# A change to a kernel

A Trainium2 kernel in Tile for eight cores. Each change is traced through the code before it is run; then its result is given, and at the end why.

## The inputs

From the reference program:

~~~python
D_MODEL = 1024
BATCH = 1
SEQ = 256
DEPTH = 2
D_MIX = D_MODEL
GMLP_HEADS = 8
FNET_GROUPS = 8
GMLP_WIDTH = D_MIX // 2
FNET_WIDTH = D_MIX - GMLP_WIDTH
GMLP_HEAD_DIM = GMLP_WIDTH // GMLP_HEADS
FNET_GROUP_DIM = FNET_WIDTH // FNET_GROUPS
CHUNK = 128
IN_COLS = 2 * GMLP_WIDTH + FNET_WIDTH
PEER_HEADS = 8
PEER_KEYS = 128
PEER_EXPERTS = PEER_KEYS * PEER_KEYS
PEER_TOPK = 16
PEER_QDIM = 256
PEER_HALF = PEER_QDIM // 2
PEER_BLOCK = 128
N_MOD = 6
EPS = 1e-6
kernel_name = 'hybrid_gmlp_fnet_peer_adaln'
_drawn_inputs = setup_float32
def setup_float32(seed: int = 0) -> dict:
    key = jax.random.key(0)
    ks = jax.random.split(key, 22)
    def nrm(k, shape, scale):
        return jax.random.normal(k, shape, jnp.float32) * scale
    L, D = DEPTH, D_MODEL
    return {
        'x': nrm(ks[0], (BATCH, SEQ, D), 1.0),
        'c': nrm(ks[1], (BATCH, D), 1.0),
        'mod_w': nrm(ks[2], (L, D, N_MOD * D), D ** -0.5),
        'mod_b': nrm(ks[3], (L, N_MOD * D), 0.02),
        'norm1_g': 1.0 + nrm(ks[4], (L, D), 0.02),
        'w_in': nrm(ks[5], (L, D, IN_COLS), D ** -0.5),
        'gmlp_ws': nrm(ks[6], (L, GMLP_HEADS, CHUNK, CHUNK), CHUNK ** -0.5),
        'gmlp_bs': 1.0 + nrm(ks[7], (L, GMLP_HEADS, CHUNK), 0.02),
        'fnet_w': nrm(ks[8], (L, FNET_GROUPS, FNET_GROUP_DIM, FNET_GROUP_DIM), FNET_GROUP_DIM ** -0.5),
        'fnet_b': nrm(ks[9], (L, FNET_GROUPS, FNET_GROUP_DIM), 0.02),
        'gain_a': 1.0 + nrm(ks[10], (L, GMLP_WIDTH), 0.02),
        'gain_b': 1.0 + nrm(ks[11], (L, FNET_WIDTH), 0.02),
        'w_out': nrm(ks[12], (L, D_MIX, D), D_MIX ** -0.5),
        'norm2_g': 1.0 + nrm(ks[13], (L, D), 0.02),
        'peer_wq': nrm(ks[14], (L, D, PEER_HEADS * PEER_QDIM), D ** -0.5),
        'peer_k1': nrm(ks[15], (L, PEER_HEADS, PEER_KEYS, PEER_HALF), PEER_HALF ** -0.5),
        'peer_k2': nrm(ks[16], (L, PEER_HEADS, PEER_KEYS, PEER_HALF), PEER_HALF ** -0.5),
        'peer_u': nrm(ks[17], (L, PEER_EXPERTS, D), D ** -0.5),
        'peer_v': nrm(ks[18], (L, PEER_EXPERTS, D), PEER_HEADS ** -0.5),
        'final_g': 1.0 + nrm(ks[19], (D,), 0.02),
    }
def setup_float32(seed=0):
    import zlib
    import numpy as np
    out = dict(_drawn_inputs(seed))
    spreads = {}
    factors = {'gmlp_bs': 12.944,
     'gain_a': 10.27,
     'gain_b': 9.858,
     'final_g': 22.987,
     'fnet_b': 2.849,
     'norm2_g': 13.752}
    for name, (base, spread) in spreads.items():
        noise = np.random.default_rng([zlib.crc32(name.encode()), seed]).standard_normal(out[name].shape)
        drawn = base * np.exp(spread * noise) if base else spread * noise
        out[name] = __import__('jax').numpy.asarray(drawn.astype(out[name].dtype))
    for name, factor in factors.items():
        out[name] = (out[name] * factor).astype(out[name].dtype)
    return out
def setup_inputs():
    return {k: jnp.asarray(v).astype(jnp.bfloat16) for k, v in setup_float32(0).items()}
~~~

## The kernel

This version passes the check below.

~~~python
import math
import numpy as np
from concourse import mybir
import concourse.bass as bass
AF = mybir.ActivationFunctionType
OP = mybir.AluOpType
AX = mybir.AxisListType
BF = mybir.dt.bfloat16
F16 = mybir.dt.float16
F32 = mybir.dt.float32
U16 = mybir.dt.uint16
I32 = mybir.dt.int32
G8 = [list(range(8))]
EPS = 1e-6
def input_shard_spec():
    A = ("core_a", "core_b", "hbm")
    return {
        "gmlp_ws": (None, A, None, None),
        "gmlp_bs": (None, A, None),
        "fnet_w": (None, A, None, None),
        "fnet_b": (None, A, None),
        "peer_wq": (None, None, A),
        "peer_k1": (None, A, None, None),
        "peer_k2": (None, A, None, None),
        "peer_u": (None, A, None),
        "peer_v": (None, A, None),
    }
def _constants():
    s = np.arange(256)
    ang = 2 * np.pi * np.outer(s, s) / 256.0
    cs = (np.cos(ang) / 16.0).reshape(2, 128, 256).transpose(1, 0, 2).reshape(128, 512)
    sn = (-np.sin(ang) / 16.0).reshape(2, 128, 256).transpose(1, 0, 2).reshape(128, 512)
    d = np.arange(64)
    a2 = 2 * np.pi * np.outer(d, d) / 64.0
    cd = np.zeros((128, 128))
    cd[:64, :64] = np.cos(a2) / 8.0
    cd[:64, 64:] = np.sin(a2) / 8.0
    iota = np.tile(127 - np.arange(128)[None], (128, 1))
    half = np.arange(128) // 64
    mask = (half[:, None] == half[None, :]).astype(np.float64)
    ident = np.eye(128)
    return np.concatenate([ident, iota, mask, cd, cs, sn], axis=1).astype(np.float16)
BLOCKS = ((0, 2, 16), (2, 8, 5), (8, 16, 1))
NCAND = sum((a1 - a0) * nb for a0, a1, nb in BLOCKS)
def _tags():
    keys = np.tile(127 - np.arange(128), 2)
    pairs = np.concatenate([(255 - (16 * np.arange(a0, a1)[:, None] + np.arange(nb)[None])).ravel()
                            for a0, a1, nb in BLOCKS])
    return np.tile(np.concatenate([keys, pairs])[None], (128, 1)).astype(np.int32)
def kernel(tc, ins, outs):
    nc = tc.nc
    V, S, P, T, SY = nc.vector, nc.scalar, nc.gpsimd, nc.tensor, nc.sync
    E = mybir.EngineType
    cdram = nc.inline_tensor(_constants(), name="kconst")
    tdram = nc.inline_tensor(_tags(), name="ktags")
    SYNC = mybir.DependencyInfo(mybir.DependencyClass.Sync, mybir.DependencyReason.DATA)
    import contextlib
    with contextlib.ExitStack() as es:
        cp = es.enter_context(tc.sbuf_pool(name="cp", bufs=1))
        wk = es.enter_context(tc.sbuf_pool(name="wk", bufs=1))
        stg = es.enter_context(tc.sbuf_pool(name="stg", bufs=8))
        uvp = es.enter_context(tc.sbuf_pool(name="uvp", bufs=16))
        pt = es.enter_context(tc.psum_pool(name="pt", bufs=2))
        pm = es.enter_context(tc.psum_pool(name="pm", bufs=4))
        po = es.enter_context(tc.psum_pool(name="po", bufs=2))
        es.enter_context(tc.manual_schedule(engines={E.PE, E.Activation, E.DVE, E.SP}))
        def ps(shape, dt=F32, tag="m"):
            pool = {"t": pt, "m": pm, "o": po}[tag]
            return pool.tile(shape, dt, name="ps_" + tag, tag=tag)
        def coll(dst, src, pat, kind):
            with tc.collective(replica_groups=G8, shared_outs=[dst], sems=1) as cc:
                (r,) = cc.sems
                inc = cc.remote_dma_broadcast_einops(dst, src, remote_sem=r, **{kind: pat})
                cc.wait_inc(r, inc, acquire=[dst])
        def warm(n):
            pw = ps([128, 512], F32, "m")
            for _ in range(n):
                T.matmul(pw[:], dmw[:, 0:128], dmw[:], start=True, stop=True)
        paced = []
        def bulk(dst, src, depth=3, after=None):
            d = SY.dma_start(dst, src)
            if after is not None:
                tc.add_manual_dep(d.ins, after.ins.name, SYNC, reason="leave the queues to an exchange")
            if len(paced) >= depth:
                tc.add_manual_dep(d.ins, paced[-depth].ins.name, SYNC, reason="pace weight loads")
            paced.append(d)
        crow = cp.tile([8, 128], BF, name="crow")
        S.dma_start(crow[:], ins["c"][0].rearrange("(c p) -> c p", p=128))
        pida = S.partition_id()
        kc = cp.tile([128, 1536], F16, name="kc")
        SY.dma_start(kc[:, 0:512], cdram[:, 0:512])
        xin = wk.tile([128, 2, 1024], BF, name="xin", tag="at")
        for j in range(2):
            SY.dma_start(xin[:, j, :], ins["x"][0, 128 * j:128 * j + 128, :])
        pid = SY.partition_id()
        dmw = cp.tile([128, 512], BF, name="dmw")
        V.memset(dmw[:], 1.0)
        dmy = cp.tile([128, 4], F32, name="dmy")
        V.memset(dmy[:], 1.0)
        def table(func):
            S.activation(dmy[:, 0:1], dmy[:, 1:2], func)
        mw = [ins["mod_w"][l].rearrange("(c p) n -> p c n", p=128) for l in range(2)]
        wma = wk.tile([128, 8, 256], BF, name="wma", tag="gr", bufs=2)
        S.dma_start(wma[:], mw[0][:, :, bass.ds(pida * 256, 256)])
        table(AF.Gelu)
        id16, iota16, mask16 = kc[:, 0:128], kc[:, 128:256], kc[:, 256:384]
        rev16 = kc[:, 240:256]
        cd16 = kc[0:64, 384:512]
        csn = kc[:, 512:1536].rearrange("p (q c s) -> p q c s", q=2, c=2)
        rowa = cp.tile([18, 128], BF, name="rowa")
        rowb = cp.tile([42, 128], BF, name="rowb")
        rowc = cp.tile([10, 128], BF, name="rowc")
        P.memset(rowb[:], 0.0)
        P.dma_start(rowa[0:16, :], ins["norm1_g"][:].rearrange("l (c p) -> (l c) p", p=128))
        P.dma_start(rowb[0:16, :], ins["norm2_g"][:].rearrange("l (c p) -> (l c) p", p=128))
        P.dma_start(rowb[16:32, 0:64], ins["gain_a"][:].rearrange("l (c p) -> (l c) p", p=64))
        P.dma_start(rowb[16:32, 64:128], ins["gain_b"][:].rearrange("l (c p) -> (l c) p", p=64))
        P.dma_start(rowb[32:40, :], ins["final_g"][:].rearrange("(c p) -> c p", p=128))
        P.dma_start(rowb[40:42, 64:128], ins["fnet_b"][:].rearrange("l o p -> (l o) p"))
        tags = cp.tile([128, 256 + NCAND], I32, name="tags")
        SY.dma_start(rowa[16:18, :], ins["mod_b"][0, bass.ds(pid * 256, 256)].rearrange("(m p) -> m p", p=128))
        win, wsr, k1r, k2r, fwr, bsr, wq, wout = {}, {}, {}, {}, {}, {}, {}, {}
        def load_win(l, q):
            return SY.dma_start(win[l][:, :, q * 64:(q + 1) * 64],
                                ins["w_in"][l].rearrange("(c p) n -> p c n", p=128)[:, :, bass.ds(pid * 64 + q * 512, 64)])
        def load_small(l):
            win[l] = wk.tile([128, 8, 192], BF, name="win", tag="win")
            for q in (2, 1, 0) if l else (2, 1):
                load_win(l, q)
                if q == 2:
                    fwr[l] = cp.tile([64, 64], BF, name=f"fwr{l}")
                    SY.dma_start(fwr[l][:], ins["fnet_w"][l, 0])
                    if not l:
                        SY.dma_start(kc[:, 512:1536], cdram[:, 512:1536])
            k1r[l] = cp.tile([128, 128], BF, name=f"k1r{l}")
            k2r[l] = cp.tile([128, 128], BF, name=f"k2r{l}")
            wsr[l] = cp.tile([128, 128], BF, name=f"wsr{l}")
            SY.dma_start(wsr[l][:], ins["gmlp_ws"][l, 0])
            bsr[l] = cp.tile([1, 128], BF, name=f"bsr{l}")
            SY.dma_start(bsr[l][:], ins["gmlp_bs"][l])
        def load_k(l):
            SY.dma_start(k1r[l][:], ins["peer_k1"][l, 0])
            SY.dma_start(k2r[l][:], ins["peer_k2"][l, 0])
        def load_q(l):
            wq[l] = wk.tile([128, 8, 256], BF, name="wq", tag="wq")
            for h in range(2):
                bulk(wq[l][:, 4 * h:4 * h + 4, :],
                     ins["peer_wq"][l, 512 * h:512 * h + 512, :].rearrange("(c p) n -> p c n", p=128))
        def load_wout(l):
            wout[l] = wk.tile([128, 8, 1024], BF, name="wout", tag="wout")
            for c in range(0, 1024, 256):
                for h in range(2):
                    bulk(wout[l][64 * h:64 * h + 64, :, c:c + 256],
                         ins["w_out"][l, 512 * h:512 * h + 512, c:c + 256].rearrange("(r p) d -> p r d", p=64), 3 + (l == 0))
        rawu, vv = {}, {}
        def load_u(l, e0=0, e1=16, after=None):
            for e in range(e0, e1):
                raw = stg.tile([128, 1024], BF, name="stg", tag="stg")
                bulk(raw[:], ins["peer_u"][l, e * 128:(e + 1) * 128, :], 3, after if e == e0 else None)
                rawu.setdefault(l, []).append(raw)
        def load_v(l, e0=0, e1=16):
            for e in range(e0, e1):
                t = uvp.tile([128, 1024], BF, name="vv", tag="vv")
                bulk(t[:], ins["peer_v"][l, e * 128:(e + 1) * 128, :])
                vv.setdefault(l, []).append(t)
        wmb = {0: [], 1: []}
        def load_mod_b(l, tags_, after=None):
            for h in range(2):
                t = wk.tile([128, 4, 512], BF, name="wmb", tag=tags_[h], bufs=2)
                for q in range(2):
                    bulk(t[:, 2 * q:2 * q + 2], mw[l][:, 4 * h + 2 * q:4 * h + 2 * q + 2, bass.ds(pid * 512 + 2048, 512)],
                         4 - l, None if h or q else after)
                wmb[l].append(t)
        def load_mod_a1():
            t = wk.tile([128, 8, 256], BF, name="wq", tag="wq")
            for h in range(2):
                bulk(t[:, 4 * h:4 * h + 4], mw[1][:, 4 * h:4 * h + 4, bass.ds(pid * 256, 256)])
            return t
        load_small(0)
        xown = cp.tile([32, 1024], BF, name="xown")
        for j in range(2):
            SY.dma_start(xown[16 * j:16 * j + 16, :], ins["x"][0, bass.ds(pid * 16 + 128 * j, 16), :])
        eps = cp.tile([128, 1], F32, name="eps")
        V.memset(eps[:], EPS)
        onb = cp.tile([128, 128], BF, name="onb")
        V.memset(onb[:], 1.0)
        mhalf = cp.tile([128, 2], F32, name="mhalf")
        V.memset(mhalf[:], -0.5)
        idb = cp.tile([128, 128], BF, name="idb")
        V.tensor_copy(idb[:], id16)
        mkb = cp.tile([128, 128], BF, name="mkb")
        V.tensor_copy(mkb[:], mask16)
        iox = cp.tile([128, 128, 8], BF, name="iox")
        warm(4)
        prc = ps([128, 8], BF, "t")
        T.transpose(prc[:], crow[:], idb[0:8, 0:8])
        ccol = cp.tile([128, 8], F32, name="ccol")
        V.tensor_copy(ccol[:], prc[:])
        th = cp.tile([128, 8], F32, name="th")
        S.activation(th[:], ccol[:], AF.Tanh, scale=0.5)
        V.tensor_scalar(th[:], th[:], 0.5, 0.5, OP.mult, OP.add)
        V.tensor_tensor(th[:], th[:], ccol[:], OP.mult)
        sc2 = cp.tile([128, 8, 2], BF, name="sc2")
        V.tensor_copy(sc2[:, :, 0], th[:])
        V.tensor_tensor(sc2[:, :, 1], th[:], sc2[:, :, 0], OP.subtract)
        modlast = []
        def do_mod(name, n, lhs, bias):
            pmod = ps([128, n, 2], F32, "t")
            for m in range(n):
                for k in range(8):
                    T.matmul(pmod[:, m, :], lhs(k, m), sc2[:, k, :], start=(k == 0), stop=(k == 7))
            mo = cp.tile([128, n], F32, name="mo" + name)
            V.tensor_tensor(mo[:], pmod[:, :, 0], bias, OP.add)
            last = V.tensor_tensor(mo[:], mo[:], pmod[:, :, 1], OP.add)
            ma = cp.tile([128, 8, n], F32, name="ma" + name)
            modlast.append(last)
            coll(ma[:], mo[:], "R p f -> S p R f", "repeat")
            return ma[:].rearrange("p r m -> p (r m)")
        def scale1(name, m, g):
            a = cp.tile([128, 8], F32, name=name)
            V.scalar_tensor_tensor(a[:], m, 1.0, g, OP.add, OP.mult)
            return a[:]
        ssq = cp.tile([128, 2], F32, name="ssq")
        junk = wk.tile([128, 2, 1024], BF, name="junk", tag="w", bufs=2)
        r0 = cp.tile([128, 2], F32, name="r0")
        def rstd(dst, src, scale):
            V.tensor_scalar(dst, src, scale, EPS, OP.mult, OP.add)
            P.tensor_tensor(dst, dst, mhalf[:, 0:dst.shape[1]], OP.pow)
        xn = wk.tile([128, 2, 1024], F16, name="xn", tag="gs", bufs=2)
        def x_norm(j):
            S.activation(junk[:, j, :], xin[:, j, :], AF.Square, accum_out=ssq[:, j:j + 1])
            rstd(r0[:, j:j + 1], ssq[:, j:j + 1], 1.0 / 1024)
            return lambda: V.tensor_scalar(xn[:, j, :], xin[:, j, :], r0[:, j:j + 1], None, OP.mult)
        wsT, kT, wfc, uT, prep = {}, {}, {}, {}, {}
        def prep_small(l):
            pmx = ps([64, 2, 64], F32, "t")
            for q in range(2):
                T.matmul(pmx[:, q, :], cd16[:, q * 64:(q + 1) * 64], fwr[l][:], start=True, stop=True)
            mx = cp.tile([64, 128], F16, name=f"mx{l}")
            V.tensor_copy(mx[:], pmx[:].rearrange("p q e -> p (q e)"))
            wfT = wk.tile([64, 8, 128], BF, name="wfT")
            prep[l] = (wfT, mx)
            def half(g):
                pw = ps([64, 4, 128], BF, "t")
                for k in range(4):
                    T.transpose(pw[:, k, :], win[l][:, 4 * g + k, 128:192], idb[:])
                return lambda: (V.tensor_copy if g else S.copy)(wfT[:, 4 * g:4 * g + 4], pw[:])
            return half
        def prep_w1(l):
            p1 = ps([128, 128], BF, "t")
            T.transpose(p1[:], wsr[l][:], idb[:])
            w1 = cp.tile([128, 128], BF, name=f"w1{l}")
            V.tensor_copy(w1[:], p1[:])
            wsT[l] = w1[:]
        def prep_small2(l):
            wfT, mx = prep[l]
            wfc[l] = cp.tile([128, 8, 128], F16, name=f"wfc{l}")
            for g in range(2):
                pf = ps([128, 4, 128], F32, "m")
                for k in range(4):
                    T.matmul(pf[:, k, :], wfT[:, g * 4 + k, :], mx[:], start=True, stop=True)
                (V.tensor_copy if g and not l else S.copy)(wfc[l][:, g * 4:g * 4 + 4, :], pf[:])
        def prep_k(l):
            p2 = ps([128, 2, 128], BF, "t")
            for i, src in enumerate((k1r[l], k2r[l])):
                T.transpose(p2[:, i, :], src[:], idb[:])
            w2 = cp.tile([128, 2, 128], BF, name=f"w2{l}")
            V.tensor_copy(w2[:], p2[:])
            kT[l] = (w2[:, 0, :], w2[:, 1, :])
        pend = []
        def u_turn(l, n, tag="t"):
            lst = uT.setdefault(l, [])
            for e in range(len(lst), min(16, len(lst) + n)):
                pu = ps([128, 8, 128], BF, tag)
                for c in range(8):
                    T.transpose(pu[:, c, :], rawu[l][e][:, c * 128:(c + 1) * 128], idb[:])
                lst.append(uvp.tile([128, 8, 128], BF, name="uT", tag="uT"))
                pend.append((lst[-1], pu))
        def u_out(engines):
            for e in engines:
                if pend:
                    t, pu = pend.pop(0)
                    (S.copy if e == "a" else V.tensor_copy)(t[:], pu[:])
        def prep_u(l, n, engines="a"):
            for i in range(n):
                u_turn(l, 1)
                u_out(engines[i % len(engines)])
        def bc(ap, n):
            return ap.unsqueeze(2).to_broadcast([128, 8, n])
        def bct(ap):
            return ap.unsqueeze(1).to_broadcast([128, 8, ap.shape[1]])
        def token_rms(scale, lhs, src, act):
            n = src.shape[2]
            sq = wk.tile([128, 8, 32], BF, name="sq", tag="sq")
            if act:
                for c in range(0, 8, 8 * 16 // n):
                    c1 = c + 8 * 16 // n
                    S.activation(sq[:, c:c1, 0:n], src[:, c:c1], AF.Square)
            else:
                V.tensor_tensor(sq[:, :, 0:n], src, src, OP.mult)
            pss = ps([128, n], F32, "m")
            for c in range(8):
                T.matmul(pss[:], lhs, sq[:, c, 0:n], start=(c == 0), stop=(c == 7))
            rr = wk.tile([128, 32], F32, name="rr", tag="rr", bufs=2)
            S.activation(rr[:, 0:n], pss[:], AF.Abs_reciprocal_sqrt, bias=eps[:], scale=scale)
            return rr[:, 0:n]
        xT = cp.tile([128, 8, 32], F32, name="xT")
        hlast = []
        def norm_mod(hg, a, b, t0, n):
            xv = xT[:, :, t0:t0 + n]
            xa = wk.tile([128, 8, 32], F32, name="xa", tag="xa")
            P.tensor_tensor(xa[:, :, 0:n], xv, bc(a, n), OP.mult)
            rr = token_rms(1.0 / 1024, onb[:], xv, True)
            table(AF.Gelu)
            V.tensor_tensor(xa[:, :, 0:n], xa[:, :, 0:n], bct(rr), OP.mult)
            h = wk.tile([128, 8, 32], F16, name="hown", tag="hown", bufs=2)
            hlast.append(V.tensor_tensor(h[:, :, 0:n], xa[:, :, 0:n], bc(b, n), OP.add))
            coll(hg, h[:, :, 0:n], "R p c t -> S p c R t", "repeat")
        def residual(pout, g, t0=0, n=32, c0=0, nc_=8):
            tmp = wk.tile([128, 8, 32], F32, name="rtmp", tag="rtmp", bufs=2)
            xv = xT[:, c0:c0 + nc_, t0:t0 + n]
            V.tensor_tensor(tmp[:, 0:nc_, 0:n], pout, g.unsqueeze(2).to_broadcast([128, nc_, n]), OP.mult)
            V.tensor_tensor(xv, xv, tmp[:, 0:nc_, 0:n], OP.add)
        def mixer(l, hc, hall, g1, turns, late_mod=None):
            uG = wk.tile([64, 256], F32, name="uG", tag="uG")
            vG = wk.tile([128, 2, 64], F32, name="vG", tag="vG")
            fF = wk.tile([128, 2, 128], F16, name="fF", tag="fF")
            vN = wk.tile([128, 2, 64], F16, name="vN", tag="vN")
            st = wk.tile([128, 2, 6], F32, name="st", tag="st")
            ag = wk.tile([128, 2, 2], F32, name="ag", tag="ag")
            rv = wk.tile([128, 2], F32, name="rv", tag="rv")
            yT = wk.tile([128, 256], F16, name="yT", tag="yT")
            def ychunks(p0, j0, nj):
                return yT[p0:p0 + 64, :].rearrange("p (s j i) -> p j s i", s=8, j=2)[:, j0:j0 + nj]
            def schunks(ap, nj):
                return ap.rearrange("p (j s i) -> p j s i", j=nj, s=8)
            def z(js, gate, late_prep=None):
                j0, nj = js[0], len(js)
                sl = slice(j0, j0 + nj)
                c0, c1 = 128 * j0, 128 * (j0 + nj)
                pv = [ps([128, 64], F32, "m") for j in js]
                ks = (0, 1, 5, 2, 6, 3, 4, 7)
                for k in ks:
                    for j in js:
                        T.matmul(pv[j - j0][:], hc(k, j), win[l][:, k, 64:128], start=(k == ks[0]), stop=(k == ks[-1]))
                for j in js:
                    S.activation(vG[:, j], pv[j - j0][:], AF.Gelu)
                for j in js:
                    V.bn_stats(st[:, j, :], vG[:, j, :])
                for j in js:
                    V.bn_aggr(ag[:, j, :], st[:, j, :])
                rstd(rv[:, sl], ag[:, sl, 1], 1.0)
                def z_u():
                    pu = ps([64, 128 * nj], F32, "m")
                    for k in range(8):
                        T.matmul(pu[:], win[l][:, k, 0:64], hall(k) if nj == 2 else hc(k, j0), start=(k == 0), stop=(k == 7))
                    S.activation(uG[:, c0:c1], pu[:], AF.Gelu)
                def z_f():
                    pf = ps([128, nj, 128], F32, "m")
                    for j in js:
                        for k in range(8):
                            T.matmul(pf[:, j - j0, :], hc(k, j), wfc[l][:, k, :], start=(k == 0), stop=(k == 7))
                    S.copy(fF[:, sl], pf[:])
                if late_prep and nj == 2:
                    late_prep()
                    z_u()
                    z_f()
                elif late_prep:
                    z_u()
                    late_prep()
                    z_f()
                else:
                    z_f()
                    z_u()
                for j in js:
                    V.tensor_scalar(vN[:, j, :], vG[:, j, :], ag[:, j, 0:1], rv[:, j:j + 1], OP.subtract, OP.mult)
                if not gate:
                    return
                if late_prep:
                    spatial()
                    fourier()
                else:
                    fourier()
                    spatial()
            def spatial():
                pa = ps([64, 256], F32, "m")
                for j in range(2):
                    o = pa[:, 128 * j:128 * j + 128]
                    T.matmul(o, onb[0:1, 0:64], bsr[l][:], start=True, stop=False)
                    T.matmul(o, vN[:, j, :], wsT[l], start=False, stop=True)
                V.tensor_tensor(ychunks(0, 0, 2), schunks(pa[:], 2), schunks(uG[:], 2), OP.mult)
            def fourier():
                pb = ps([128, 256], F32, "m")
                i = 0
                for ch in range(2):
                    for q in range(2):
                        T.matmul(pb[64:128, :], fF[:, ch, q * 64:(q + 1) * 64], csn[:, q, ch, :], start=(i == 0), stop=(i == 3))
                        i += 1
                S.activation(ychunks(64, 0, 2), schunks(pb[64:128, :], 2), AF.Identity, bias=fb[l])
                table(AF.Abs_reciprocal_sqrt)
            def rest():
                yr = wk.tile([128, 8, 32], F16, name="yr", tag="yr")
                coll(yr[:], yT[:].rearrange("p (s t) -> p s t", s=8), "R p S t -> S p R t", "rearrange")
                if late_mod:
                    late_mod()
                if turns[0]:
                    u_turn(l, 2, "o")
                    u_out("vva")
                    u_turn(l, 1)
                else:
                    warm(5)
                yg = wk.tile([128, 8, 32], F32, name="yg", tag="yg")
                P.tensor_tensor(yg[:], yr[:], bc(gain[l], 32), OP.mult)
                rr = token_rms(1.0 / 512, mkb[:], yr[:], False)
                yn = wk.tile([128, 8, 32], F16, name="yn", tag="yn")
                V.tensor_tensor(yn[:], yg[:], bct(rr), OP.mult)
                if turns[0]:
                    u_turn(l, 1)
                    u_turn(l, 1, "o")
                    u_out("avav")
                else:
                    warm(3)
                    u_out("av")
                for h in range(2):
                    pw = ps([128, 4, 32], F32, "m")
                    for c in range(4):
                        for r in range(8):
                            d0 = (4 * h + c) * 128
                            T.matmul(pw[:, c, :], wout[l][:, r, d0:d0 + 128], yn[:, r, :], start=(r == 0), stop=(r == 7))
                    residual(pw[:], g1()[:, 4 * h:4 * h + 4], 0, 32, 4 * h, 4)
                u_turn(l, turns[1])
                warm(4 - 2 * turns[1])
            return z, rest
        def peer(l, a2, b2, g2, fill, plan, turned, mid=()):
            hg = wk.tile([128, 8, 8, 32], F16, name="hg", tag="hg")
            norm_mod(hg[:], a2, b2, 0, 32)
            def hc(k, j):
                return hg[:, k, :, 16 * j:16 * j + 16]
            def hall(k):
                return hg[:, k].rearrange("p r t -> p (r t)")
            u_out("va")
            fill(1)
            pk, qTs = [], []
            def scores(j, a):
                T.matmul(pk[j][:, a, :], qTs[j][:, a], kT[l][a], start=True, stop=True)
            for j in range(2):
                pq = ps([128, 2, 128], F32, "m")
                for a in range(2):
                    for k in range(8):
                        T.matmul(pq[:, a, :], wq[l][:, k, a * 128:(a + 1) * 128], hc(k, j), start=(k == 0), stop=(k == 7))
                    if j and not a:
                        scores(0, 0)
                        scores(0, 1)
                qT = wk.tile([128, 2, 128], F16, name="qT", tag="qT", bufs=2)
                (S.copy if j else V.tensor_copy)(qT[:], pq[:])
                qTs.append(qT)
                pk.append(ps([128, 2, 128], F32, "o"))
            at = wk.tile([128, 16, 256], BF, name="at", tag="at")
            def dense(g):
                prep_u(l, turned[g] - len(uT[l]))
                pa = ps([128, 2, 256], F32, "m")
                for i in range(2):
                    for k in range(8):
                        T.matmul(pa[:, i, :], uT[l][2 * g + i][:, k, :], hall(k), start=(k == 0), stop=(k == 7))
                S.activation(at[:, 2 * g:2 * g + 2, :], pa[:], AF.Gelu)
            d = {}
            lists = {}
            def top16(dst, src, tmp, n):
                for q in range(n):
                    V.max(dst[q][:, 0:8], src[q])
                for q in range(n):
                    V.match_replace(tmp[q], dst[q][:, 0:8], src[q], -3.0e38)
                for q in range(n):
                    V.max(dst[q][:, 8:16], tmp[q])
            def low(ap):
                return ap.bitcast(U16).rearrange("p (k two) -> p k two", two=2)[:, :, 0]
            sel = {}
            def select_a(j):
                key = wk.tile([128, 2, 128], F32, name="key", tag="key", bufs=2)
                V.scalar_tensor_tensor(key[:].rearrange("p a n -> p (a n)").bitcast(I32),
                                       pk[j][:].rearrange("p a n -> p (a n)").bitcast(I32),
                                       -128, tags[:, 0:256], OP.bitwise_and, OP.bitwise_or)
                tmp = wk.tile([128, 2, 128], F32, name="tkt", tag="tkt", bufs=2)
                v12 = wk.tile([128, 2, 16], F32, name="v12", tag="v12", bufs=2)
                top16([v12[:, a, :] for a in range(2)], [key[:, a, :] for a in range(2)], [tmp[:, a, :] for a in range(2)], 2)
                sel[j] = v12
            def select_b(j):
                v12 = sel[j]
                cand = wk.tile([128, NCAND], F32, name="cand", tag="cand", bufs=2)
                n0 = 0
                for a0, a1, nb in BLOCKS:
                    n1 = n0 + (a1 - a0) * nb
                    V.tensor_tensor(cand[:, n0:n1].rearrange("p (a b) -> p a b", b=nb),
                                    v12[:, 0, a0:a1].unsqueeze(2).to_broadcast([128, a1 - a0, nb]),
                                    v12[:, 1, 0:nb].unsqueeze(1).to_broadcast([128, a1 - a0, nb]), OP.add)
                    n0 = n1
                i12 = wk.tile([128, 2, 16], U16, name="i12", tag="i12", bufs=2)
                V.tensor_scalar(i12[:].rearrange("p a k -> p (a k)"), low(v12[:].rearrange("p a k -> p (a k)")), 127, None,
                                OP.bitwise_and)
                V.scalar_tensor_tensor(cand[:].bitcast(I32), cand[:].bitcast(I32), -256, tags[:, 256:], OP.bitwise_and,
                                       OP.bitwise_or)
                sc = wk.tile([128, 16], F32, name="sc", tag="sc", bufs=2)
                ctmp = wk.tile([128, NCAND], F32, name="ctmp", tag="ctmp", bufs=2)
                top16([sc], [cand[:]], [ctmp[:]], 1)
                mh = wk.tile([128, 1], F32, name="mh", tag="mh", bufs=2)
                V.tensor_scalar(mh[:], sc[:, 0:1], -0.5, None, OP.mult)
                sel[j] = (sc, mh)
                ab = wk.tile([128, 2, 16], U16, name="ab", tag="ab", bufs=2)
                V.tensor_scalar(ab[:, 0, :], low(sc[:]), 4, 15, OP.logical_shift_right, OP.bitwise_and)
                V.tensor_scalar(ab[:, 1, :], low(sc[:]), 15, None, OP.bitwise_and)
                eq = wk.tile([128, 2, 16, 16], BF, name="eq", tag="eq", bufs=2)
                V.tensor_tensor(eq[:].rearrange("p h k a -> p (h k) a"),
                                ab[:].rearrange("p h k -> p (h k)").unsqueeze(2).to_broadcast([128, 32, 16]),
                                rev16.unsqueeze(1).to_broadcast([128, 32, 16]), OP.is_equal)
                pr2 = wk.tile([128, 2, 16, 16], BF, name="pr2", tag="pr2", bufs=2)
                V.tensor_tensor(pr2[:], eq[:], i12[:].unsqueeze(2).to_broadcast([128, 2, 16, 16]), OP.mult)
                lst = wk.tile([128, 48], BF, name="lst", tag="lst", bufs=2)
                with nc.allow_low_precision(reason="one-hot sum of integers below 128 is exact"):
                    V.reduce_sum(lst[:, 0:32].rearrange("p (h k) -> p h k", h=2), pr2[:], axis=AX.X)
                lists[j] = lst
            def tanh(j):
                sc, mh = sel[j]
                d[j] = wk.tile([128, 2, 16], F32, name="d", tag="d", bufs=2)
                S.activation(d[j][:, 0, :], sc[:], AF.Tanh, bias=mh[:], scale=0.5)
            def weights(j):
                lst = lists[j]
                den = wk.tile([128, 1], F32, name="den", tag="den", bufs=2)
                V.tensor_scalar(d[j][:, 1, :], d[j][:, 0, :], -1.0, 1.0, OP.mult, OP.add)
                V.reciprocal(d[j][:, 1, :], d[j][:, 1, :])
                V.scalar_tensor_tensor(d[j][:, 0, :], d[j][:, 0, :], 1.0, d[j][:, 1, :], OP.add, OP.mult, accum_out=den[:])
                V.reciprocal(den[:], den[:])
                V.tensor_scalar(lst[:, 32:48], d[j][:, 0, :], den[:], None, OP.mult)
                lr = wk.tile([16, 3, 8, 16], BF, name="lr", tag="lr", bufs=2)
                coll(lr[:], lst[:].rearrange("p (q k) -> p q k", q=3), "R (S i) q k -> S i q R k", "rearrange")
                lists[j] = lr
            lts = {}
            def columns(j):
                plt = ps([128, 3, 16], BF, "t")
                for q in range(3):
                    T.transpose(plt[:, q, :], lists[j][:, q].rearrange("i r k -> i (r k)"), idb[0:16, 0:16])
                lts[j] = wk.tile([128, 3, 16], BF, name="lt", tag="lt", bufs=2)
                S.copy(lts[j][:], plt[:])
            grs, ohs, gss = {}, {}, {}
            def onehots(j, h):
                def ltb(q):
                    return lts[j][:, q, 8 * h:8 * h + 8].unsqueeze(1).to_broadcast([128, 128, 8])
                o1 = wk.tile([128, 128, 8], BF, name="o1", tag="o1", bufs=4)
                V.tensor_tensor(o1[:], iox[:], ltb(0), OP.is_equal)
                o2 = wk.tile([128, 128, 8], BF, name="o2", tag="o2", bufs=2)
                V.tensor_tensor(o2[:], iox[:], ltb(1), OP.is_equal)
                V.tensor_tensor(o1[:], o1[:], ltb(2), OP.mult)
                ohs[j, h] = (o1, o2)
            def gates(j, h):
                o1, o2 = ohs[j, h]
                if h == 0:
                    gss[j] = wk.tile([128, 128, 16], BF, name="gs", tag="gs", bufs=2)
                gs = gss[j]
                for g in range(2):
                    pg = ps([128, 4, 128], F32, "m")
                    for i in range(4):
                        t = 4 * g + i
                        T.matmul(pg[:, i, :], o2[:, :, t], o1[:, :, t], start=True, stop=True)
                    S.copy(gs[:, :, 8 * h + 4 * g:8 * h + 4 * g + 4].rearrange("p e t -> p t e"), pg[:])
                if h == 1:
                    gr = wk.tile([128, 8, 16, 16], BF, name="gr", tag="gr", bufs=2)
                    coll(gr[:].rearrange("p r e t -> p r (e t)"), gs[:].rearrange("p (s e) t -> p s (e t)", s=8),
                         "R p S f -> S p R f", "rearrange")
                    grs[j] = gr
            ws = {}
            def weigh(j):
                w = wk.tile([128, 16, 8, 16], BF, name="w", tag="w", bufs=2)
                av = at[:].rearrange("p e (r j t) -> p j e r t", j=2, t=16)[:, j]
                gv = grs[j][:].rearrange("p r e t -> p e r t")
                for e in range(0, 16, 4):
                    V.tensor_tensor(w[:, e:e + 4], gv[:, e:e + 4], av[:, e:e + 4], OP.mult)
                ws[j] = w
            sds, rcs, paccs = {}, {}, {}
            def values(j, c):
                if c == 0:
                    sds[j] = wk.tile([128, 8, 8, 16], BF, name="sd", tag="sd", bufs=2)
                sd = sds[j]
                if c % 4 == 0:
                    paccs[j] = ps([128, 4, 128], F32, "o")
                pacc = paccs[j] if c < 7 else ps([128, 1, 128], F32, "m")
                cc = c % 4 if c < 7 else 0
                for e in range(16):
                    T.matmul(pacc[:, cc, :], vv[l][e][:, c * 128:(c + 1) * 128],
                             ws[j][:, e].rearrange("p r t -> p (r t)"), start=(e == 0), stop=(e == 15))
                c0 = {3: 0, 6: 4, 7: 7}.get(c)
                if c0 is not None:
                    (V.tensor_copy if c == 7 else S.copy)(sd[:, :, c0:c + 1, :],
                                                          pacc[:, 0:c + 1 - c0].rearrange("p c (s t) -> p s c t", t=16))
            def reduce_out(j):
                rcs[j] = wk.tile([128, 8, 128], BF, name="rc", tag="rc", bufs=2)
                coll(rcs[j][:], sds[j][:].rearrange("p s c t -> p s (c t)"), "R p S f -> S p R f", "rearrange")
            def add_out(j):
                psum = ps([128, 128], F32, "m")
                for r in range(8):
                    T.matmul(psum[:], idb[:], rcs[j][:, r, :], start=(r == 0), stop=(r == 7))
                residual(psum[:].rearrange("p (c t) -> p c t", t=16), g2(), 16 * j, 16)
            select_a(0)
            select_b(0)
            steps = {"d": dense, "s": lambda j: [scores(j, a) for a in range(2)], "a": select_a, "b": select_b, "e": tanh, "w": weights, "c": columns, "o": lambda n: onehots(n // 2, n % 2),
                     "g": lambda n: gates(n // 2, n % 2), "W": weigh, "V": lambda n: values(n // 10, n % 10), "R": reduce_out,
                     "A": add_out, "F": fill, "M": lambda n: mid[n](), "T": lambda n: table(AF.Abs_reciprocal_sqrt)}
            for step in plan.split():
                steps[step[0]](int(step[1:]))
        warm(8)
        xn0 = x_norm(0)
        xn0()
        xn1 = x_norm(1)
        pra = ps([128, 18], BF, "t")
        T.transpose(pra[:], rowa[:], idb[0:18, 0:18])
        cola = cp.tile([128, 18], F32, name="cola")
        V.tensor_copy(cola[:], pra[:])
        n1g = {l: cola[:, 8 * l:8 + 8 * l] for l in range(2)}
        mA = do_mod("a", 2, lambda k, m: wma[:, k, m * 128:(m + 1) * 128], cola[:, 16:18])
        ioc = P.tensor_copy(iox[:], iota16.unsqueeze(2).to_broadcast([128, 128, 8]))
        tc.add_manual_dep(ioc.ins, modlast[0].ins.name, SYNC, reason="leave the engine to the norms")
        w0 = load_win(0, 0)
        tc.add_manual_dep(w0.ins, modlast[0].ins.name, SYNC, reason="leave the queues to an exchange")
        load_mod_b(0, ("w", "gs"), modlast[0])
        SY.dma_start(rowc[0:4, :], ins["mod_b"][0, bass.ds(pid * 512 + 2048, 512)].rearrange("(m p) -> m p", p=128))
        SY.dma_start(rowc[4:6, :], ins["mod_b"][1, bass.ds(pid * 256, 256)].rearrange("(m p) -> m p", p=128))
        SY.dma_start(rowc[6:10, :], ins["mod_b"][1, bass.ds(pid * 512 + 2048, 512)].rearrange("(m p) -> m p", p=128))
        load_wout(0)
        load_k(0)
        load_u(0, 0, 3)
        load_q(0)
        bulk(tags[:], tdram[:, :])
        load_u(0, 3, 5)
        xn1()
        pxT = [ps([128, 4, 256], F16, "m"), ps([128, 1, 256], F16, "o"), ps([128, 3, 256], F16, "m")]
        def px(c):
            return pxT[0][:, c] if c < 4 else pxT[1][:, 0] if c == 4 else pxT[2][:, c - 5]
        for j in range(2):
            for c in (0, 5, 1, 6, 2, 7, 3, 4):
                T.transpose(px(c)[:, j * 128:(j + 1) * 128], xn[:, j, c * 128:(c + 1) * 128], id16)
            if j:
                half1 = half(1)
            else:
                half = prep_small(0)
                half(0)()
        warm(5)
        a10 = scale1("a10", mA[:, 8:16], n1g[0])
        hT0 = wk.tile([128, 8, 256], F16, name="hT0", tag="hg")
        for c in range(8):
            if c < 5:
                V.tensor_scalar(hT0[:, c, :], px(c), a10[:, c:c + 1], mA[:, c:c + 1], OP.mult, OP.add)
            else:
                S.activation(hT0[:, c, :], px(c), AF.Identity, bias=mA[:, c:c + 1], scale=a10[:, c:c + 1])
        half1()
        colb = cp.tile([128, 42], F32, name="colb")
        colc = cp.tile([128, 10], F32, name="colc")
        def prep_0():
            prep_w1(0)
            prep_small2(0)
            prb = ps([128, 42], BF, "t")
            T.transpose(prb[:], rowb[:], idb[0:42, 0:42])
            V.tensor_copy(colb[:], prb[:])
        n2g = {l: colb[:, 8 * l:8 + 8 * l] for l in range(2)}
        gain = {l: colb[:, 16 + 8 * l:24 + 8 * l] for l in range(2)}
        fg = colb[:, 32:40]
        fb = {l: colb[64:128, 40 + l:41 + l] for l in range(2)}
        mods = {}
        def mod_g(l, bias):
            m = do_mod(f"b{l}", 4, lambda k, m: wmb[l][k // 4][:, k % 4, m * 128:(m + 1) * 128], bias)
            mods[l] = dict(g1=m[:, 0:8], b2=m[:, 8:16], g2=m[:, 24:32], s2=m[:, 16:24])
        def mod_b():
            prr = ps([128, 10], BF, "t")
            T.transpose(prr[:], rowc[:], idb[0:10, 0:10])
            V.tensor_copy(colc[:], prr[:])
            mod_g(0, colc[:, 0:4])
            pxo = ps([128, 8, 32], BF, "t")
            for c in range(8):
                T.transpose(pxo[:, c, :], xown[:, c * 128:(c + 1) * 128], idb[0:32, 0:32])
            V.tensor_copy(xT[:], pxo[:])
        wma1 = []
        def loads_1():
            load_mod_b(1, ("gs", "gs"))
        def loads_1b():
            load_q(1)
            load_wout(1)
        def mod_1c():
            mod_g(1, colc[:, 6:10])
        def mod_1():
            mods["a1"] = do_mod("a1", 2, lambda k, m: wma1[0][:, k, m * 128:(m + 1) * 128], colc[:, 4:6])
        def mod_1b():
            mods["a11"] = scale1("a11", mods["a1"][:, 8:16], n1g[1])
        def prep_1():
            half = prep_small(1)
            for g in range(2):
                half(g)()
        def prep_1b():
            prep_w1(1)
            prep_small2(1)
        z, rest = mixer(0, lambda k, j: hT0[:, k, 128 * j:128 * j + 128], lambda k: hT0[:, k, :],
                        lambda: mods[0]["g1"], (0, 0), mod_b)
        z((0, 1), True, prep_0)
        rest()
        def fill0(i):
            if i == 1:
                load_u(0, 5, 8, hlast[-1])
                load_v(0, 0, 4)
                load_u(0, 8, 16)
                load_v(0, 4, 16)
                load_small(1)
                load_k(1)
                u_turn(0, 2)
                warm(4)
                u_turn(0, 1, "o")
                u_out("vav")
                warm(3)
                prep_k(0)
                wma1.append(load_mod_a1())
                load_u(1, 0, 8)
            else:
                u_turn(1, 1)
        h1 = []
        def h1_early():
            h1.append(wk.tile([128, 2, 8, 8, 16], F16, name="hg", tag="hg"))
            norm_mod(h1[0][:, 0], mods["a11"], mods["a1"][:, 0:8], 0, 16)
        mix1 = []
        def z_early():
            mix1.extend(mixer(1, lambda k, j: h1[0][:, j, k].rearrange("p r i -> p (r i)"), None, lambda: mods[1]["g1"], (2, 1)))
            def late():
                prep_1b()
                mod_1c()
                table(AF.Abs_reciprocal_sqrt)
            mix1[0]((0,), False, late)
        ofs, oalls = [], []
        ob = wk.tile([64, 1024], BF, name="ob", tag="ob")
        def final_norm(j):
            xv = xT[:, :, 16 * j:16 * j + 16]
            of = wk.tile([128, 8, 16], BF, name="of", tag="of", bufs=2)
            V.tensor_tensor(of[:], xv, bc(fg, 16), OP.mult)
            sq = wk.tile([128, 8, 32], BF, name="sq", tag="sq")
            S.activation(sq[:, :, 0:16], xv, AF.Square)
            ofs.append((of, sq))
        def final_out(j):
            of, sq = ofs[j]
            p0, p1 = 32 * j, 32 * j + 16
            pss = ps([64, 1], F32, "m")
            for c in range(8):
                T.matmul(pss[p0:p1, :], sq[:, c, 0:16], onb[:, 0:1], start=(c == 0), stop=(c == 7))
            rr = wk.tile([64, 1], F32, name="rrf", tag="rrf", bufs=2)
            S.activation(rr[p0:p1, :], pss[p0:p1, :], AF.Abs_reciprocal_sqrt, bias=eps[p0:p1, :], scale=1.0 / 1024)
            pf = [ps([64, 4, 128], BF, "t") for _ in range(2)]
            for c in range(8):
                T.transpose(pf[c // 4][p0:p1, c % 4, :], of[:, c, :], idb[:])
            S.activation(ob[p0:p1, 0:512], pf[0][p0:p1].rearrange("p c d -> p (c d)"), AF.Copy, scale=rr[p0:p1, :])
            if j:
                V.tensor_scalar(ob[p0:p1, 512:1024], pf[1][p0:p1].rearrange("p c d -> p (c d)"), rr[p0:p1, :], None, OP.mult)
            else:
                S.activation(ob[p0:p1, 512:1024], pf[1][p0:p1].rearrange("p c d -> p (c d)"), AF.Copy, scale=rr[p0:p1, :])
            if not j:
                oalls.append(wk.tile([64, 8, 1024], BF, name="oall", tag="wout"))
            oall = oalls[0][p0:p1]
            coll(oall, ob[p0:p1, :], "R p f -> S p R f", "repeat")
            SY.dma_start(outs[0][0, 128 * j:128 * j + 128, :].rearrange("(r p) d -> p r d", p=16), oall)
        a20 = scale1("a20", mods[0]["s2"], n2g[0])
        peer(0, a20, mods[0]["b2"], lambda: mods[0]["g2"], fill0,
             "d0 s1 e0 w0 d1 a1 b1 d2 d3 c0 e1 o0 w1 o1 d4 g0 d5 c1 g1 d6 o2 o3 d7 W0 g2 g3 M3 T0 V00 V01 V02 V03 W1 V04 V05 V06 M0 M6 V07 R0 "
             "V10 V11 V12 M1 V13 A0 V14 M4 V15 M2 V16 V17 R1 M5 A1 F2", (4, 6, 8, 10, 12, 14, 16, 16),
             (mod_1, mod_1b, prep_1, loads_1, h1_early, z_early, loads_1b, mod_1c))
        norm_mod(h1[0][:, 1], mods["a11"], mods["a1"][:, 0:8], 16, 16)
        load_u(1, 8, 12, hlast[-1])
        u_turn(1, 1)
        u_turn(1, 2, "o")
        u_out("vvav")
        u_turn(1, 2)
        def fill1(i):
            load_u(1, 12, 16, hlast[-1])
            load_v(1)
            warm(5)
            prep_k(1)
            warm(5)
        mix1[0]((1,), True)
        mix1[1]()
        a21 = scale1("a21", mods[1]["s2"], n2g[1])
        peer(1, a21, mods[1]["b2"], lambda: mods[1]["g2"],
             fill1,
             "d0 s1 e0 w0 d1 a1 b1 d2 d3 c0 e1 o0 w1 o1 d4 d5 g0 g1 c1 o2 o3 d6 d7 W0 g2 g3 T0 V00 V01 V02 V03 W1 V04 V05 V06 V07 R0 "
             "V10 V11 V12 V13 V14 V15 V16 V17 R1 A0 M0 M1 A1", (12, 12, 13, 14, 15, 16, 16, 16), (lambda: final_norm(0), lambda: final_out(0)))
        final_norm(1)
        final_out(1)
~~~

## The check

Each version is built for the chip and then run in the instruction-level simulator with its race detector on. The run must end, and the outputs must be finite and agree with the reference within bounds. A version can fail by a data race, a semaphore race, a deadlock, NaN or inf, wrong values, a read of memory that it has not written, or a refusal by the build. The simulator fills memory that was never written with NaN and refuses most reads of bytes that still belong to an earlier tile. Tile gives a tile its slot at its first write; tiles of one tag take their slots in the order in which the code first writes them, while other ready work may be reordered; a deadlock over slots is found when the kernel is built.

## Change 1, to the kernel above

~~~diff
--- before.py
+++ after.py
@@ -204,8 +204,8 @@
         V.tensor_copy(sc2[:, :, 0], th[:])
         V.tensor_tensor(sc2[:, :, 1], th[:], sc2[:, :, 0], OP.subtract)
         modlast = []
-        def do_mod(name, n, lhs, bias):
-            pmod = ps([128, n, 2], F32, "t")
+        def do_mod(name, n, lhs, bias, later=False):
+            pmod = ps([128, n, 2], F32, "m" if later else "t")
             for m in range(n):
                 for k in range(8):
                     T.matmul(pmod[:, m, :], lhs(k, m), sc2[:, k, :], start=(k == 0), stop=(k == 7))
@@ -214,8 +214,10 @@
             last = V.tensor_tensor(mo[:], mo[:], pmod[:, :, 1], OP.add)
             ma = cp.tile([128, 8, n], F32, name="ma" + name)
             modlast.append(last)
-            coll(ma[:], mo[:], "R p f -> S p R f", "repeat")
-            return ma[:].rearrange("p r m -> p (r m)")
+            def gather():
+                coll(ma[:], mo[:], "R p f -> S p R f", "repeat")
+                return ma[:].rearrange("p r m -> p (r m)")
+            return gather if later else gather()
         def scale1(name, m, g):
             a = cp.tile([128, 8], F32, name=name)
             V.scalar_tensor_tensor(a[:], m, 1.0, g, OP.add, OP.mult)
@@ -401,22 +403,22 @@
             def rest():
                 yr = wk.tile([128, 8, 32], F16, name="yr", tag="yr")
                 coll(yr[:], yT[:].rearrange("p (s t) -> p s t", s=8), "R p S t -> S p R t", "rearrange")
-                if late_mod:
-                    late_mod()
+                gather = late_mod()
                 if turns[0]:
-                    u_turn(l, 2, "o")
                     u_out("vva")
+                    u_turn(l, 1, "o")
                     u_turn(l, 1)
                 else:
                     warm(5)
                 yg = wk.tile([128, 8, 32], F32, name="yg", tag="yg")
                 P.tensor_tensor(yg[:], yr[:], bc(gain[l], 32), OP.mult)
+                if gather:
+                    gather()
                 rr = token_rms(1.0 / 512, mkb[:], yr[:], False)
                 yn = wk.tile([128, 8, 32], F16, name="yn", tag="yn")
                 V.tensor_tensor(yn[:], yg[:], bct(rr), OP.mult)
                 if turns[0]:
-                    u_turn(l, 1)
-                    u_turn(l, 1, "o")
+                    u_turn(l, 2, "o")
                     u_out("avav")
                 else:
                     warm(3)
@@ -664,7 +666,11 @@
         fb = {l: colb[64:128, 40 + l:41 + l] for l in range(2)}
         mods = {}
         def mod_g(l, bias):
-            m = do_mod(f"b{l}", 4, lambda k, m: wmb[l][k // 4][:, k % 4, m * 128:(m + 1) * 128], bias)
+            m = do_mod(f"b{l}", 4, lambda k, m: wmb[l][k // 4][:, k % 4, m * 128:(m + 1) * 128], bias, l == 1)
+            if l:
+                return lambda: split_mod(l, m())
+            split_mod(l, m)
+        def split_mod(l, m):
             mods[l] = dict(g1=m[:, 0:8], b2=m[:, 8:16], g2=m[:, 24:32], s2=m[:, 16:24])
         def mod_b():
             prr = ps([128, 10], BF, "t")
@@ -682,7 +688,7 @@
             load_q(1)
             load_wout(1)
         def mod_1c():
-            mod_g(1, colc[:, 6:10])
+            return mod_g(1, colc[:, 6:10])
         def mod_1():
             mods["a1"] = do_mod("a1", 2, lambda k, m: wma1[0][:, k, m * 128:(m + 1) * 128], colc[:, 4:6])
         def mod_1b():
@@ -722,10 +728,10 @@
             norm_mod(h1[0][:, 0], mods["a11"], mods["a1"][:, 0:8], 0, 16)
         mix1 = []
         def z_early():
-            mix1.extend(mixer(1, lambda k, j: h1[0][:, j, k].rearrange("p r i -> p (r i)"), None, lambda: mods[1]["g1"], (2, 1)))
+            mix1.extend(mixer(1, lambda k, j: h1[0][:, j, k].rearrange("p r i -> p (r i)"), None, lambda: mods[1]["g1"], (2, 1), mod_1c))
             def late():
+                prep_1()
                 prep_1b()
-                mod_1c()
                 table(AF.Abs_reciprocal_sqrt)
             mix1[0]((0,), False, late)
         ofs, oalls = [], []
@@ -761,7 +767,7 @@
         a20 = scale1("a20", mods[0]["s2"], n2g[0])
         peer(0, a20, mods[0]["b2"], lambda: mods[0]["g2"], fill0,
              "d0 s1 e0 w0 d1 a1 b1 d2 d3 c0 e1 o0 w1 o1 d4 g0 d5 c1 g1 d6 o2 o3 d7 W0 g2 g3 M3 T0 V00 V01 V02 V03 W1 V04 V05 V06 M0 M6 V07 R0 "
-             "V10 V11 V12 M1 V13 A0 V14 M4 V15 M2 V16 V17 R1 M5 A1 F2", (4, 6, 8, 10, 12, 14, 16, 16),
+             "V10 V11 V12 M1 V13 A0 V14 M4 V15 V16 V17 R1 M5 A1 F2", (4, 6, 8, 10, 12, 14, 16, 16),
              (mod_1, mod_1b, prep_1, loads_1, h1_early, z_early, loads_1b, mod_1c))
         norm_mod(h1[0][:, 1], mods["a11"], mods["a1"][:, 0:8], 16, 16)
         load_u(1, 8, 12, hlast[-1])
@@ -770,6 +776,8 @@
         u_out("vvav")
         u_turn(1, 2)
         def fill1(i):
+            if i == 4:
+                return warm(4)
             load_u(1, 12, 16, hlast[-1])
             load_v(1)
             warm(5)
@@ -781,6 +789,6 @@
         peer(1, a21, mods[1]["b2"], lambda: mods[1]["g2"],
              fill1,
              "d0 s1 e0 w0 d1 a1 b1 d2 d3 c0 e1 o0 w1 o1 d4 d5 g0 g1 c1 o2 o3 d6 d7 W0 g2 g3 T0 V00 V01 V02 V03 W1 V04 V05 V06 V07 R0 "
-             "V10 V11 V12 V13 V14 V15 V16 V17 R1 A0 M0 M1 A1", (12, 12, 13, 14, 15, 16, 16, 16), (lambda: final_norm(0), lambda: final_out(0)))
+             "V10 V11 V12 V13 V14 V15 V16 V17 R1 A0 M0 M1 A1 F4", (12, 12, 13, 14, 15, 16, 16, 16), (lambda: final_norm(0), lambda: final_out(0)))
         final_norm(1)
         final_out(1)
~~~

### Trace

1. The diff in order.
 - `do_mod` gains `later`. When set, `pmod` moves from tag "t" (2 slots) to "m" (4 slots), and the exchange into `ma` becomes the closure `gather`.
 - `rest` calls `late_mod()` without a guard, runs `gather` after `yg`, and reorders the `u_turn`/`u_out` calls on tags "t" and "o".
 - `mod_g(1)` returns a lambda; `split_mod` is new; `mod_1c` returns the lambda.
 - `z_early` passes `mod_1c` as `late_mod`; `late()` gains `prep_1` and loses `mod_1c`.
 - Plan 0 loses `M2`. `fill1(4)` and a final `F4` add four warm matmuls.

2. Can `late_mod()` be None? Mixer 0 is given `mod_b` and mixer 1 now gets `mod_1c`. `mod_b` returns None, so `if gather:` skips for layer 0, where `do_mod` still exchanges at once: `return gather if later else gather()`. `split_mod(0, m)` then fills `mods[0]`, before `g1()` and before `a20`. Both mixers are covered.

3. Is `mods[1]` set before its first read? In layer 1's `rest`, `gather()` runs `split_mod(1, m())` after `yg`. The first read is `g1()` in the residual loop, later in the same function. `a21`, `b2` and `g2` come after `mix1[1]()`. The names resolve in time.

4. Do the modulation operands survive until `rest`? `pmod` reads `wmb[1]`, two tiles of tag "gs" loaded at `M3`. The next "gs" tiles are those of `peer(1)`'s `gates`, coded after `rest`, so their slots wait for these reads. `colc[:, 6:10]` was written in `mod_b`; `sc2` is in the constant pool. Nothing overwrites them.

5. Is `pmod` legal in "m"? [128,4,2] fp32 is 32 bytes per partition, within one bank. Each m runs its eight accumulating matmuls to the end, at both hi and lo columns, before the next `start=True`. The Trainium skill (PSUM) says a first matmul clears the written bits of the whole bank but not its data, so finished columns stay. The two DVE adds, one PSUM input each, read after the last matmul. Tile supplies the waits.

6. Can the deferred exchange cycle? `yr`'s exchange is coded first, then `yg` on GpSimd waits for `yr`, then `ma`'s exchange. `mo` depends on PE and DVE work among others, but `pmod`'s matmuls need no `ma`. The code order is the same on all eight cores. `ma` is a fresh tile under its own name, `mab1`, with its own `wait_inc` and `acquire`. `residual` reads it only through those acquired bytes. No wait points back at itself.

7. Does moving `prep_1` feed `prep_1b` and `z_f` in time? With `js=(0,)`, `nj` is 1, so the middle branch runs: `z_u()`, `late_prep()`, `z_f()`. `prep_1` fills `prep[1]`, `mx1` and `wfT` from `win[1]` and `fwr[1]`, both loaded by `load_small(1)` in `fill0(1)`. `prep_small2(1)` then writes `wfc[1]`, read first in `z_f`. `wsT[1]` is read in `spatial`, during the second `z`. The earlier matmuls on `win[1]` columns 0:128 only read.

8. "t" slots inside `late()`: `pmx`, `pw`, `pw`, `p1`, each evacuated right after its transposes. `pend` is empty there because `F2` comes after `M5`. Two slots suffice.

9. Pending tiles before `rest` of layer 1. `F2` leaves one "t". After `norm_mod`: one more "t", two "o", and `u_out("vvav")` empties all four. `u_turn(1, 2)` leaves two "t"; `uT[1]` has length 6. The second `z` uses only "m".

10. Now `rest`. `u_out("vva")` takes the two "t". `u_turn(l, 1, "o")` gives o1 and `u_turn(l, 1)` gives t1; length 8. After `yn`, `u_turn(l, 2, "o")` gives o2 and o3; length 10. `po` has two slots, and o1's reader is coded only afterwards, in `u_out("avav")`: a takes o1, v takes t1, a takes o2, v takes o3. So o3's first transpose needs o1's slot, released by a copy that stands later in the code. Is this a deadlock?

11. Per queue. PE: the matmuls of `pss`, then o2, then o3, which waits for o1's copy, then `pw`. ACT: `rr`, then copy o1, then copy o2. Copy o1 needs only o1's transposes, long issued, its `uT` slot, and `rr` ahead of it. `rr` needs `pss`, which PE issues before o3. The `uT` slot comes from layer 0's dense phase, finished. DVE: `yn` needs `yg` and `rr`, then copy t1, then copy o3. Nothing ahead of copy o1 on ACT needs o3 or later PE work. PE therefore pauses until ACT has copied o1, and continues. Slots are assigned at first write, and ACT's copy is ready work on another queue, so the build need not find a cycle. o3 would wait for the release, so it does not overwrite o1 unread either.

12. Counts afterwards. `u_out("avav")` empties o1, t1, o2, o3. `u_turn(l, turns[1])` with 1 gives length 11 and one pending "t". Previously the length was 12, matching `turned[0]` = 12. Now `u_out("va")` in `peer` drains the one, and `dense(0)` calls `prep_u(1, 1)`, bringing 12. Expert tiles 0 and 1 are used by g=0, so contents match indices. `rawu[1][11]` comes from `load_u(1, 8, 12)`. `load_u(1, 12, 16)` needs staging slots of raws 4 to 7, already transposed. The pacing chain has no backward edge.

13. `pk` in `peer(1)` takes "o" slots after o2 and o3 are copied. Those copies stand earlier on ACT and DVE, so the slots free up.

14. `F4`: `int("4")` reaches `fill1(4)`, which returns `warm(4)`. `pw` is a [128,512] fp32 tile, one bank, written and never read; `dmw` is initialised. `mid` keeps its indices, and `M2`/`M7` are no longer called. Outputs are untouched.

15. Weighing. Data and names trace correctly, and exchanges stay in one order. The riskiest new access is o3's first transpose, on the third "o" tile while o1 is unread. It is closed by `u_out("avav")`, whose first copy depends on nothing PE does after that point. What remains is the chance that the build treats this later-coded release as a deadlock. The forecast is a pass.

Verdict before the run: it passes the check (chance of passing: 69 in 100).

### Result

The version passed the check.

## Why change 1 passed

A near version deadlocked:

~~~text
concourse.bass_interp.DeadlockException: Deadlock detected!
Tile ps_t_1882 (needed by I-1883, InstMatmult from kernel.py::211) is waiting for a slot of tag 't' of pool 'pt' (bufs=2); all of that tag's slots are held by ps_t_1809, ps_t_1819.
If the tiles on a line above must be live at the same time, raise bufs= for their tag or give some of them another tag.
Core 0, ins I-1884, InstMatmult from kernel.py::211 deadlocked waiting for instruction I-1883, InstMatmult from kernel.py::211 to start in instruction I-1884
Core 0, ins I-1885, InstMatmult from kernel.py::211 deadlocked waiting for instruction I-1884, InstMatmult from kernel.py::211 to start in instruction I-1885
[cut]
~~~

From that version to this one:

~~~diff
--- before.py
+++ after.py
@@ -206,5 +206,5 @@
         modlast = []
         def do_mod(name, n, lhs, bias, later=False):
-            pmod = ps([128, n, 2], F32, "t")
+            pmod = ps([128, n, 2], F32, "m" if later else "t")
             for m in range(n):
                 for k in range(8):
~~~

The place most easily broken is `pmod` of layer 1, now written inside `rest`. Just before the second `z`, `u_turn(1, 2)` fills both "t" slots (`bufs=2`) and leaves them in `pend`; that `z` uses only "m". `rest` then calls `gather = late_mod()` before `u_out("vva")`, whose first two letters send both copies to DVE.

Were `pmod` tagged "t", its first matmul would need a slot that only those copies free. They are coded behind `V.tensor_tensor(mo[:], pmod[:, :, 0], bias, OP.add)` on DVE, an engine listed in `manual_schedule`, so kept in written order. That add waits for the matmuls: a closed cycle.

The near version ran exactly this: `ps_t_1882`, needed by the matmul I-1883, waits while `ps_t_1809` and `ps_t_1819` hold tag 't'. The message does not name the holders' code, but at that point only the two `u_turn` tiles of that tag are still unread. Their numbers differ by ten, which fits one PSUM tile, eight transposes and one `uT` tile.

`"m" if later else "t"` removes the cycle: the earlier "m" tiles, `pa` and `pb` among them, have readers coded before `late_mod()`. The rule, from code and message: a third tile of a two-slot tag cannot start when the holders' readers sit in order behind its own reader. The kernel before the change used "t" safely, because `late()` called `mod_1c` while `pend` was empty.

On a chip. No chip run of this version is shown, and a pass in the simulator leaves that open.

The trace in hindsight. The forecast was right, but the trace missed the risk that decided the case. Step 9 counted the two pending "t" tiles correctly. Step 5 asked only about bytes and written bits in "m", never whether "t" had a free slot. Nobody joined the two.

Step 15 names o3 as the riskiest access. Its reasoning in steps 10 and 11 holds: o1's copy on ACT needs nothing from o3. The pass settles step 15's doubt that the build would call this later-coded release a deadlock.

Step 14 is false where it says "`M2`/`M7` are no longer called": `M7` was in neither plan before; only `M2` was removed. Step 8 slips in a detail that changes nothing: `pmx` is filled by matmuls, not by transposes.

The other numbers, including lengths 6, 8, 10 and 11, recount correctly.

To carry over. When a change moves a PSUM tile's first write to another point in a manually scheduled kernel, count the tiles of its tag still unread there, and check whether their readers are coded behind the new tile's own reader on the same engine.
